# A change to a kernel

A Trainium2 kernel in raw Bass. Each change is traced through the code before it is run; then its result is given, and at the end why.

## The inputs

From the reference program:

~~~python
D_MODEL = 1024
BATCH = 1
SEQ = 256
DEPTH = 1
DEC_BATCH = 8
DEC_SEQ = 16
PAST_LEN = 128
CHUNK = 64
Q_BLOCK = 128
N_MEM = 256
H_R = 4
DK_R = 64
DV_R = 128
ROPE_BASE = 10000.0
H_F = 8
D_F = 64
H_M = 4
D_M = 128
N_BRANCH = 3
N_GROUPS = 4
E_PER_GROUP = 8
D_EXPERT = 256
TOP_K = 2
EPS = 1e-6
RQK_W = H_R * DK_R
RV_W = H_R * DV_R
FOX_W = H_F * D_F
MEM_W = H_M * D_M
GATE_W = N_BRANCH * D_MODEL
SPLIT_SIZES = (RQK_W, RQK_W, RV_W, RV_W, FOX_W, FOX_W, FOX_W, H_F, MEM_W, GATE_W)
SPLIT_POINTS = tuple(sum(SPLIT_SIZES[:i + 1]) for i in range(len(SPLIT_SIZES) - 1))
N_IN = sum(SPLIT_SIZES)
kernel_name = 'hybrid_retention_fox_hmoe_stream_step'
F32 = jnp.float32
~~~

The reference program's inputs, by name, type and shape:

~~~text
x_prompt: float32 [1, 256, 1024]
x_sample: float32 [8, 16, 1024]
state_ret: float32 [1, 8, 4, 64, 128]
cache_fox_k: float32 [1, 8, 128, 8, 64]
cache_fox_v: float32 [1, 8, 128, 8, 64]
cache_fox_logf: float32 [1, 8, 128, 8]
cache_mem_k: float32 [1, 8, 256, 4, 128]
cache_mem_v: float32 [1, 8, 256, 4, 128]
mem_prompt: float32 [1, 256, 1024]
g_norm1: float32 [1, 1024]
w_in: float32 [1, 1024, 6664]
b_forget: float32 [1, 8]
g_fox_q: float32 [1, 64]
g_fox_k: float32 [1, 64]
g_mem_q: float32 [1, 128]
g_mem_in: float32 [1, 1024]
w_mem_kv: float32 [1, 1024, 1024]
g_mem_k: float32 [1, 128]
g_ret_out: float32 [1, 128]
w_br_ret: float32 [1, 512, 1024]
w_br_fox: float32 [1, 512, 1024]
w_br_mem: float32 [1, 512, 1024]
w_out: float32 [1, 1024, 1024]
g_norm2: float32 [1, 1024]
w_route_group: float32 [1, 1024, 4]
b_route_group: float32 [1, 4]
w_route_expert: float32 [1, 1024, 32]
b_route_expert: float32 [1, 32]
w_exp_gate: float32 [1, 4, 8, 1024, 256]
w_exp_up: float32 [1, 4, 8, 1024, 256]
w_exp_down: float32 [1, 4, 8, 256, 1024]
~~~

## The kernel

This version passes the check below. Parts that the changes do not touch are left out, as marked.

~~~python
from contextlib import ExitStack
import numpy as np
import concourse.bass as bass
from concourse import mybir
ALU = mybir.AluOpType
ACT = mybir.ActivationFunctionType
F32 = mybir.dt.float32
F32R = mybir.dt.float32r
AX = mybir.AxisListType.X
P = 128
D = 1024
KT = D // P
T = 3
TOK = T * P
SEQ, NB, NI, PAST, NMEM = 256, 8, 16, 128, 256
HR, HF, HM = 4, 8, 4
NG, NE, DE = 4, 8, 256
EPS = 1e-6
BIG = 1e30
GRAN = 2 * 512
CHUNKS = ([("mem", 8, 2)] * 2 + [("in", 8, 3)] * 7 + [("gate", 8, 3)] * 6 + [("br", 4, 3)] * 6 + [("out", 8, 3)] * 2)
C_MK, C_MV, C_RQK, C_RV, C_RG, C_FQ, C_FK, C_MQ, C_FV = range(9)
C_GATE, C_BR, C_OUT = 9, 15, 21
FIRST = [sum(c[1] // 2 for c in CHUNKS[:i]) for i in range(len(CHUNKS) + 1)]
NGRAN = FIRST[-1]
RAW_SLOTS, PART_SLOTS, PIECES = 4, 3, 18
# ... lines 27 to 40 left out
CAP = P // 2
# ... lines 42 to 49 left out
N_GAIN = _at
def schedule():
    s = []
    ahead = 2
    for g in range(ahead + 1):
# ... lines 55 to 61 stand in the diff
            s.append(("split", split))
            split += 1
        s.append(("k", g))
        s.extend(prep.get(g, []))
    for c in range(C_GATE):
        for g in range(FIRST[c], FIRST[c + 1]):
            granule(g)
# ... lines 69 to 112 left out
    def turned(i, two):
        s.append(("unit_p", i))
# ... lines 115 to 290 left out
def program(nc, io):
# ... lines 292 to 295 left out
    with ctx:
        base = (nc.sbuf_base + 31) // 32 * 32
        def at(name, shape, offset, dt=F32):
            return nc.alloc_sbuf_tensor_at(name, shape, dt, offset=base + offset)
        def sem(name):
            return ctx.enter_context(nc.semaphore(name))
        KB = 1024
# ... lines 303 to 308 left out
        o_z = o_raw + 4 * GRAN * (RAW_SLOTS + 2 * PART_SLOTS)
# ... lines 310 to 317 left out
        gain = at("gain", [P, N_GAIN], o_gain)
# ... lines 319 to 322 left out
        def gn(name):
            a, n = GAIN[name]
            return gain[:, a:a + n]
        used = [0]
        def sm(n):
            a = used[0]
            used[0] += n
# ... lines 330 to 336 stand in the diff
        zf, zneg, ze, zl, logf = (sm(24) for _ in range(5))
        fq_col = sm(16)
        fq_s = sm(8)
        pick8 = sm(P)
        hs, hr = sm(24), sm(24)
        nmax, rsum, rinv = sm(2), sm(2), sm(2)
        rss, rrs = sm(T * HR), sm(T * HR)
        ss2, rstd2, newton = sm(6), sm(3), sm(24)
        hT_hi = at("hT_hi", [P, KT, TOK], o_h, F32R)
        hT_lo = at("hT_lo", [P, KT, TOK], o_h + 12 * KB, F32R)
        mT_hi = at("mT_hi", [P, KT, TOK], o_h, F32R)
        mT_lo = at("mT_lo", [P, KT, TOK], o_ot, F32R)
# ... lines 349 to 351 left out
        memT_hi = at("memT_hi", [P, KT, NMEM], o_ot, F32R)
        memT_lo = at("memT_lo", [P, KT, NMEM], o_ot + 8 * KB, F32R)
        oT = at("oT", [P, 12, TOK], o_ot)
        oT_hi = at("oT_hi", [P, 12, TOK], o_turned, F32R)
        oT_lo = at("oT_lo", [P, 12, TOK], o_ot, F32R)
        h2T = at("h2T", [P, KT, TOK], o_z + 96 * KB)
        qtab = at("qtab", [P, HR, P], o_ot + 6 * KB)
        dtab = at("dtab", [P, HR, 256], o_ot + 14 * KB)
        raw = at("raw", [P, RAW_SLOTS, GRAN], o_raw)
        w_hi = at("w_hi", [P, PART_SLOTS, GRAN], o_raw + 4 * GRAN * RAW_SLOTS, F32R)
# ... lines 362 to 370 stand in the diff
        fqT = at("fqT", [P, 4, TOK], o_turned + 6 * KB)
        fkT = at("fkT", [P, 4, TOK], o_turned + 12 * KB)
        mqT = at("mqT", [P, 4, TOK], o_turned + 18 * KB)
        mkT = at("mkT", [P, 4, NMEM], o_turned + 24 * KB)
        NF_ROWS = P
        nf_p = at("nf_p", [P, 256], o_sums, F32R)
        nf_hi, nf_lo = nf_p[0:8, :], nf_p[32:40, :]
# ... lines 378 to 406 left out
        xs = at("xs", [P, 2, KT, 256], o_raw)
# ... lines 408 to 428 left out
        ov_h2T = at("ov_h2T", [P, KT, TOK], o_raw)
# ... lines 430 to 442 left out
        x2_kept = nc.dram_tensor("x2_kept", [P, T, D], F32, kind="Internal").ap()
        ps = ctx.enter_context(nc.psum_tensor("banks", [P, 8, 512], F32))
        s_xT_ffw, s_xtok_gain, s_const_logc = (sem(n) for n in ("s_xT_ffw", "s_xtok_gain", "s_const_logc"))
        s_memT = [sem(f"s_memT{i}") for i in range(2)]
        s_ret_in, s_x2, s_route_in, s_y = (sem(n) for n in ("s_ret_in", "s_x2", "s_route_in", "s_y"))
        s_out, s_fk_out, s_state_out, hi_ready, lo_ready, gran_used, ss_ready = (sem(n) for n in ("s_out", "s_fk_out", "s_state_out", "hi_ready", "lo_ready", "gran_used", "ss_ready"))
        rstd_ready, act_hi, act_lo, acc_evac, post_done, sq_ready, hr_ready, ff_ready = (sem(n) for n in ("rstd_ready", "act_hi", "act_lo", "acc_evac", "post_done", "sq_ready", "hr_ready", "ff_ready"))
        zneg_ready, ln_ready, logf_ready, turn_ready, even_turned, odd_turned, sums_fqs_ready, sums_evac = (sem(n) for n in ("zneg_ready", "ln_ready", "logf_ready", "turn_ready", "even_turned", "odd_turned", "sums_fqs_ready", "sums_evac"))
        fqs_ready, qdup_ready, kmask_ready, ret_s, ret_m, ret_q, ret_o = (sem(n) for n in ("fqs_ready", "qdup_ready", "kmask_ready", "ret_s", "ret_m", "ret_q", "ret_o"))
# ... lines 452 to 458 stand in the diff
        rows_ready, rows_out, xhi_ready, xparts_ready, pick_ready, gather_done, xs_even, xs_odd, gu_ready = (sem(n) for n in ("rows_ready", "rows_out", "xhi_ready", "xparts_ready", "pick_ready", "gather_done", "xs_even", "xs_odd", "gu_ready"))
        pick_group, compact_done, info_done, info_out, xg_hi_ready, xg_lo_ready = (sem(n) for n in ("pick_group", "compact_done", "info_done", "info_out", "xg_hi_ready", "xg_lo_ready"))
        s_xrow = [sem(f"s_xrow{i}") for i in range(2)]
        silu_ready, h_ready, hT_ready, hT_evac, dn_ready, yhi_ready, ylo_ready, back_ready = (sem(n) for n in ("silu_ready", "h_ready", "hT_ready", "hT_evac", "dn_ready", "yhi_ready", "ylo_ready", "back_ready"))
        overflow_ready, ov_x, ov_xT, ov_gu, ov_silu, ov_hd, ov_tr = (sem(n) for n in ("overflow_ready", "ov_x", "ov_xT", "ov_gu", "ov_silu", "ov_hd", "ov_tr"))
        ov_hTe, ov_down, ov_acc = (sem(n) for n in ("ov_hTe", "ov_down", "ov_acc"))
        ov_w = [sem(f"ov_w{i}") for i in range(2)]
        sc_ready, acc_done, dve_step, pool_step = (sem(n) for n in ("sc_ready", "acc_done", "dve_step", "pool_step"))
        raw_in = [sem(f"raw_in{i}") for i in range(RAW_SLOTS)]
        foxc_in = [sem(f"foxc_in{i}") for i in range(4)]
        mem_or_second_k = memk_in = [sem(f"mem_or_second_k{i}") for i in range(2)]
        mem_or_second_v = memv_in = [sem(f"mem_or_second_v{i}") for i in range(2)]
        tile_evac = [sem(f"tile_evac{t}") for t in range(2)]
        zeros_and_new, sums_hi, sums_lo = sem("zeros_and_new"), sem("sums_hi"), sem("sums_lo")
        gu_half, ot_hi, ot_lo = sem("gu_half"), sem("ot_hi"), sem("ot_lo")
        piece_in = [sem(f"piece_in{i}") for i in range(PIECES)]
        class Chain:
            def __init__(self, eng, s):
                self.eng, self.s, self.n = eng, s, 0
            def __call__(self, ins):
                self.n += 1
# ... lines 480 to 485 stand in the diff
            return (mem_or_second_k if c % 6 // 2 == 1 else mem_or_second_v)[c % 2]
        def wait_second(pe, c):
# ... lines 488 to 501 left out
        def bank_of(c, t):
            if c < C_GATE:
                return ((0, 1), (2, 3), (4, 5, 6), (7, 0, 1), (2, 3, 4), (5, 6, 7), (0, 1, 2), (3, 4, 5), (0, 1, 2))[c][t]
            if c < C_BR + 4:
                return t
            return 3 * ((c - C_BR + 1) % 2) + t
# ... lines 508 to 526 left out
        TURN_BANK = [6, 7, 6, 7, 6, 7, 3, 4]
# ... lines 528 to 544 left out
        NORMS = {C_MK: (mk[:, :, :], 8, P, "mem_k", 0), C_FQ: (fq, 24, 64, "fox_q", 1), C_FK: (fk, 24, 64, "fox_k", 2), C_MQ: (mq, 12, P, "mem_q", 3)}
# ... lines 546 to 554 left out
        def turn_out(eng, copy, i):
# ... lines 556 to 559 left out
            scale = {"fq": 64 ** -0.5, "mq": P ** -0.5}.get(name, 1.0)
# ... lines 561 to 685 left out
        def _(sp):
            def load(dst, src, s):
                sp.dma_start(dst, src).then_inc(s, 16)
# ... lines 689 to 695 stand in the diff
                if c >= PIECES:
                    old = c - PIECES
                    sp.wait_ge((gu_half, gu_ready, dn_ready)[old % 6 // 2], old // 6 + (1 if old % 6 // 2 else 2))
                load(piece[c % PIECES][:, :], io["wexp"][e, :, 2048 * part:2048 * part + 2048], piece_in[c % PIECES])
            def load_half(c, half):
                part, e, old = c % 6 // 2, 2 * (c // 6) + c % 2, c - PIECES
                sp.wait_ge((gu_half, gu_ready, dn_ready)[old % 6 // 2], old // 6 + (1 if old % 6 // 2 else 2))
                src = io["wexp"][e, :, 2048 * part:2048 * part + 2048]
                dst, s = piece[c % PIECES], second_in(c) if half else piece_in[c % PIECES]
                if part == 1:
                    load(dst[:, 1024 * half:1024 * half + 1024], src[:, 1024 * half:1024 * half + 1024], s)
# ... lines 707 to 721 stand in the diff
                    granule(i + RAW_SLOTS)
                    early = i - FIRST[C_BR + 3] + 1
                    if early == 5:
                        sp.wait_ge(br_add, 6)
                    if 1 <= early < 6:
# ... lines 727 to 737 stand in the diff
                        load(logc, io["logc"], s_const_logc)
                elif kind == "post" and i == C_MV:
                    sp.wait_ge(gran_used, FIRST[2])
                    sp.wait_ge(ss_ready, 5)
                    sp.wait_ge(act_lo, 17)
                    load(qtab[:, :, :], io["qtab"], s_ret_in)
                    load(dtab[:, :, :], io["dtab"], s_ret_in)
                elif kind == "forget":
                    sp.wait_ge(ff_ready, 1)
                    load(state[:, :, :, :], io["state"], s_ret_in)
                elif kind == "mem_caches":
                    sp.wait_ge(gran_used, FIRST[C_BR])
# ... lines 750 to 753 left out
                elif kind == "unit_v" and units[i][0] == "foxs" and units[i][1] == NB - 1:
                    sp.wait_ge(u_v, i + 1)
                    for b in range(2, 4):
                        load(memv[b][:, :], io["memc"][b, :, 1024:2048], memv_in[b // 2])
                elif kind == "unit_v" and units[i][0] == "mems" and units[i][1] < 2:
                    a = units[i][1]
                    sp.wait_ge(u_v, i + 1)
                    for b in (2 * a + 4, 2 * a + 5):
                        load(memv[b % 4][:, :], io["memc"][b, :, 1024:2048], memv_in[b // 2 % 2])
                elif kind == "unit_s" and units[i][0] == "mems" and units[i][1] < 2:
                    a = units[i][1]
                    sp.wait_ge(u_s, i + 1)
# ... lines 766 to 787 left out
            for c in range(12, 6 * PAIRS):
# ... lines 789 to 791 left out
                if c in (PIECES, PIECES + 1):
                    if c == PIECES:
                        for half in range(2):
                            sp.wait_ge(gu_half, half + 1)
                            cols = slice(1024 * half, 1024 * half + 1024)
# ... lines 797 to 805 left out
            with if_overflow(sp):
                sp.wait_ge(dn_ready, PAIRS + 1)
# ... lines 808 to 810 left out
                with sp.Fori(0, NG * NE // 2 - 1) as i:
                    for b in range(2):
                        sp.wait_ge(ov_down, 12 * i + 6 * b + 6)
                        load(wgu_o[b][:, :], io["wexp"][bass.ds(2 * i + b + 2, 1)].rearrange("a p c -> p (a c)"), ov_w[b])
                sp.wait_ge(s_y, 16 * NG + 16)
                load(ov_rows[:, :, :], io["y"], s_x2)
                sp.wait_ge(ov_acc, 6 * NG * NE + 1)
                sp.dma_start(io["y"], ov_y[:, :, :]).then_inc(s_x2, 16)
                sp.wait_ge(s_x2, 128)
            with sp.Else():
                pass
            sp.wait_ge(s_y, 16 * NG + 16)
        @block.scalar
        def _(act):
# ... lines 825 to 835 stand in the diff
                elif kind == "norm1":
# ... lines 837 to 843 stand in the diff
                elif kind == "split":
                    act.wait_ge(raw_in[i % RAW_SLOTS], 16 * (i // RAW_SLOTS + 1))
                    if i >= PART_SLOTS:
# ... lines 847 to 854 stand in the diff
                    act.wait_ge(rstd_ready, 1)
                    act.wait_ge(gran_used, FIRST[i + 1])
# ... lines 857 to 876 left out
                    for t in range(CHUNKS[i][2]):
                        sc = rstd[:, 3 + t:4 + t] if i < C_RQK else rstd[:, t:t + 1]
                        last = t == CHUNKS[i][2] - 1
                        act.activation(dst[:, t, :], ps[:, bank_of(i, t), :], f, scale=sc).then_inc(acc_evac if last else tile_evac[t], 1)
                elif kind == "forget":
                    act.wait_ge(ff_ready, 1)
                    act.activation(ffT[0:16, :], ps[0:16, 6, 0:TOK], ACT.Copy).then_inc(ff_ready, 1)
# ... lines 884 to 941 left out
                elif kind == "unit_o":
# ... lines 943 to 945 left out
                    if what == "foxs":
                        cols = slice(SEQ + a * NI, SEQ + (a + 1) * NI)
                        for hl in range(2):
                            half = slice(64 * hl, 64 * hl + 64)
# ... lines 950 to 957 left out
                elif kind == "parts":
# ... lines 959 to 965 left out
                    act.activation(oT_hi[:, i, :], oT[:, i, :], ACT.Copy).then_inc(ot_hi, 1)
# ... lines 967 to 969 left out
                elif kind == "turn_merged":
                    for j in range(4 * i, 4 * i + 4):
                        act.wait_ge(mt_ready, j + 1)
                        act.activation(mT_hi[:, j, :], ps[:, MERGED_BANK[j], 0:TOK], ACT.Copy).then_inc(mt_hi, 1)
# ... lines 974 to 978 left out
                            act.wait_ge(ss2_ready, 3 * i + t)
                        act.activation(sq_scratch[:, :], x2[:, t, 512 * i:512 * i + 512], ACT.Square, accum_out=ss2[:, 3 * i + t:3 * i + t + 1]).then_inc(ss2_ready, 1)
# ... lines 981 to 991 stand in the diff
                    if i == 1:
                        for t in range(T):
                            act.wait_ge(xlo_psum, t + 1)
                            act.activation(x_lo[i][t][:, :], ps[:, t, :], ACT.Copy).then_inc(xparts_ready, 1)
            for what, a, j, bank, _ in moe:
# ... lines 997 to 1000 left out
                elif what == "compact":
                    act.wait_ge(compact_done, j + 1)
                    act.wait_ge(info_out, 1)
                    act.activation(xg_hi[:, 512 * j:512 * j + 512], ps[:, bank, :], ACT.Copy, scale=r_mine[:, 5:6]).then_inc(xg_hi_ready, 1)
                elif what == "rows":
# ... lines 1006 to 1009 left out
                    act.activation(slotrow[a % 2][:, :, :], ps[:, bank, :].rearrange("p (n c) -> p n c", n=4), ACT.Copy).then_inc(rows_out, 1)
                elif what == "split_rows":
# ... lines 1012 to 1014 left out
                    for n in range(2):
                        cols = slice(512 * n, 512 * n + 512)
                        act.activation(xg_hi[:, cols], xrow[a % 2][:, cols], ACT.Copy, scale=r_mine[:, 5:6]).then_inc(xg_hi_ready, 1)
                elif what == "gather" and j % 2 == 0:
                    act.wait_ge(gather_done, 4 * a + j + 1)
                    if a >= 2:
# ... lines 1021 to 1032 stand in the diff
                    act.wait_ge(gu_ready, a + 1)
                    if a:
                        act.wait_ge(h_ready, a)
                    act.activation(act_g[:, :], ps[:, 2 + a % 2, 0:DE], ACT.Silu).then_inc(silu_ready, 1)
                elif what == "y_out":
                    act.wait_ge(sc_ready, 2 * a)
                    for n in range(2):
                        act.wait_ge(dn_ready, a + (n if a == PAIRS - 1 else 0) + 1)
                        act.activation(y_hi[:, 512 * n:512 * n + 512], ps[:, 5 + n, :], ACT.Copy).then_inc(yhi_ready, 1)
            with if_overflow(act):
                act.wait_ge(acc_done, 2 * NG + 2)
                for t in range(T):
                    ins = act.activation(ov_diag[:, t, :], ident, ACT.Copy, scale=rstd2[:, t:t + 1])
# ... lines 1046 to 1052 stand in the diff
                        act.activation(ov_g[:, t, :], ps[:, t, 0:DE], ACT.Silu).then_inc(ov_silu, 1)
                    for t in range(T):
                        act.wait_ge(ov_tr, 3 * e + t + 1)
                        act.activation(ov_hT[:, t, :], ps[:, 3 + t, 0:DE], ACT.Copy).then_inc(ov_hTe, 1)
# ... lines 1057 to 1059 left out
        def _(dve):
            chain = Chain(dve, dve_step)
            for kind, *arg in steps:
# ... lines 1063 to 1073 stand in the diff
                    dve.tensor_tensor(ffw_lo, ffw.rearrange("p (k n) -> p k n", n=8), ffw_hi.bitcast(F32), ALU.subtract).then_inc(act_lo, 1)
                elif kind == "norm1":
                    dve.wait_ge(ss_ready, 5)
                    chain(dve.tensor_scalar(ss, ss, 1.0 / D, EPS, ALU.mult, ALU.add))
                    rsqrt(dve, chain, rstd, ss, 5).then_inc(rstd_ready, 1)
# ... lines 1079 to 1086 stand in the diff
                elif kind == "post" and i in NORMS:
                    _, rows, n, g, order = NORMS[i]
                    dve.wait_ge(sq_ready, order + 1)
                    chain(dve.tensor_reduce(hs[:, 0:rows], zq[:, 0:rows * n].rearrange("p (r n) -> p r n", n=n), AX, ALU.add))
                    chain(dve.tensor_scalar(hs[:, 0:rows], hs[:, 0:rows], 1.0 / n, EPS, ALU.mult, ALU.add))
                    if order:
                        dve.wait_ge(post_done, POSTED[last_norm[order - 1]])
# ... lines 1094 to 1100 stand in the diff
                    dve.scalar_tensor_tensor(zneg, zf, -1.0, zf, ALU.mult, ALU.min).then_inc(zneg_ready, 1)
                    dve.wait_ge(ln_ready, 2)
# ... lines 1103 to 1107 left out
                elif kind == "decay_sums":
                    dve.wait_ge(sums_fqs_ready, 1)
                    dve.tensor_tensor(pick8, ps[:, 4, P:256], cst("ownbatch"), ALU.mult).then_inc(zeros_and_new, 1)
# ... lines 1111 to 1177 left out
                elif kind == "merge":
# ... lines 1179 to 1181 left out
                    for t in range(T):
                        dve.tensor_tensor(z[:, GATE_SLOT[c], t, :], ps[:, bank_of(i, t), :], z[:, GATE_SLOT[c], t, :], ALU.mult).then_inc(br_mul, 1)
# ... lines 1184 to 1194 left out
                elif kind == "turn_merged":
                    for j in range(4 * i, 4 * i + 4):
                        dve.wait_ge(mt_hi, j + 1)
                        dve.tensor_tensor(mT_lo[:, j, :], ps[:, MERGED_BANK[j], 0:TOK], mT_hi[:, j, :].bitcast(F32), ALU.subtract).then_inc(mt_evac, 1)
                elif kind == "residual":
# ... lines 1200 to 1203 left out
                    for t in range(T):
# ... lines 1205 to 1207 left out
                            dve.wait_ge(gran_used, FIRST[C_OUT + i + 1])
                        dve.tensor_tensor(x2[:, t, 512 * i:512 * i + 512], ps[:, bank_of(C_OUT + i, t), :], x2[:, t, 512 * i:512 * i + 512], ALU.add).then_inc(x2_ready, 1)
# ... lines 1210 to 1216 stand in the diff
                    chain(dve.tensor_scalar(ss2[:, 0:T], ss2[:, 0:T], 1.0 / D, EPS, ALU.mult, ALU.add))
                    rsqrt(dve, chain, rstd2, ss2[:, 0:T], T).then_inc(rstd2_ready, 1)
# ... lines 1219 to 1225 left out
            for what, a, j, bank, _ in moe:
# ... lines 1227 to 1237 left out
                elif what == "compact_low":
                    dve.wait_ge(xg_hi_ready, j + 1)
                    cols = slice(512 * j, 512 * j + 512)
                    dve.scalar_tensor_tensor(xg_lo[:, cols], ps[:, bank, :], r_mine[:, 5:6], xg_hi[:, cols].bitcast(F32), ALU.mult, ALU.subtract).then_inc(xg_lo_ready, 1)
# ... lines 1242 to 1263 left out
                elif what == "split_rows":
                    for n in range(2):
                        dve.wait_ge(xg_hi_ready, 2 * a + n + 1)
                        cols = slice(512 * n, 512 * n + 512)
                        dve.scalar_tensor_tensor(xg_lo[:, cols], xrow[a % 2][:, cols], r_mine[:, 5:6], xg_hi[:, cols].bitcast(F32), ALU.mult, ALU.subtract).then_inc(xg_lo_ready, 1)
                elif what == "pick_half":
                    dve.wait_ge(info_out, 2)
                    cols = slice(P * j, P * j + P)
                    chain(dve.tensor_scalar(pick[:, cols], cst2("iota1")[:, cols], r_mine[:, 0:1], None, ALU.is_equal))
                    dve.scalar_tensor_tensor(pick[:, cols], cst2("iota1")[:, cols], r_mine[:, 1:2], pick[:, cols].bitcast(F32), ALU.is_equal, ALU.add).then_inc(pick_ready, 1)
# ... lines 1274 to 1280 stand in the diff
                    dve.wait_ge(gather_done, 4 * a)
                    dve.wait_ge(info_out, a // 2 + 3)
# ... lines 1283 to 1285 left out
                elif what == "gather_out" and j % 2 == 1:
                    dve.wait_ge(gather_done, 4 * a + j + 1)
                    if a >= 2:
# ... lines 1289 to 1295 stand in the diff
                elif what == "slot_weight":
                    rows = slotrow[a // 4 % 2][:, :, :]
# ... lines 1298 to 1302 left out
                elif what == "y_out":
                    for n in range(2):
                        dve.wait_ge(yhi_ready, 2 * a + n + 1)
                        cols = slice(512 * n, 512 * n + 512)
                        dve.tensor_tensor(y_lo[:, cols], ps[:, 5 + n, :], y_hi[:, cols].bitcast(F32), ALU.subtract).then_inc(ylo_ready, 1)
                elif what == "acc_out":
                    if a:
                        dve.wait_ge(s_xrow[a % 2], 16 * rows_fetched(a))
                    for n in range(2):
                        dve.wait_ge(sc_ready, 8 * a + 7 + n)
                        cols = slice(512 * n, 512 * n + 512)
                        dve.tensor_tensor(xrow[a % 2][:, cols], ps[:, n, :], xrow[a % 2][:, cols], ALU.add).then_inc(acc_done, 1)
# ... lines 1315 to 1325 left out
            with if_overflow(dve):
                dve.wait_ge(acc_done, 2 * NG + 2)
                chain(dve.memset(ov_y[:, :, :], 0.0))
                with dve.Fori(0, NG * NE) as e:
# ... lines 1330 to 1334 left out
                    for j in range(6):
                        t, n = divmod(j, 2)
                        cols = slice(512 * n, 512 * n + 512)
                        dve.wait_ge(ov_down, 6 * e + j + 1)
                        dve.tensor_tensor(ov_y[:, t, cols], ps[:, j, :], ov_y[:, t, cols], ALU.add).then_inc(ov_acc, 1)
# ... lines 1340 to 1345 left out
        def _(pool):
# ... lines 1347 to 1349 left out
            pool.memset(nf_p[:, :].bitcast(F32), 0.0).then_inc(zeros_and_new, 1)
            for kind, *arg in steps:
                i = arg[0] if arg else 0
                if kind == "post":
# ... lines 1354 to 1356 left out
                    if i in NORMS:
                        rows_ap, rows, n, g, order = NORMS[i]
                        x = rows_ap.rearrange("p t (h n) -> p (t h) n", n=n)
                        sq = zq[:, 0:rows * n].rearrange("p (r n) -> p r n", n=n)
                        if order:
# ... lines 1362 to 1368 stand in the diff
                            pool.wait_ge(post_done, POSTED[i])
                            store(io["mem_k"], mk[:, :, :], s_out)
# ... lines 1371 to 1423 left out
                elif kind == "unit_s" and i + 1 < NU:
                    what, a, t = units[i + 1]
                    if what == "foxs":
                        if a >= 2:
                            pool.wait_ge(u_s, i)
                        cols = slice(SEQ + a * NI, SEQ + (a + 1) * NI)
# ... lines 1430 to 1433 left out
                        for hl in range(2):
                            half = slice(64 * hl, 64 * hl + 64)
# ... lines 1436 to 1461 left out
                    pool.tensor_copy(before_b[:, :], cst2("before"))
# ... lines 1463 to 1465 left out
            for what, a, j, bank, _ in moe:
# ... lines 1467 to 1484 left out
                elif what == "rows_in":
# ... lines 1486 to 1489 left out
                    pool.indirect_dma_start(xrow[a % 2][:, :], None, y_rows, bass.IndirectOffsetOnAxis(ap=r_rows[:, 2 * a:2 * a + 1], axis=0),
                                            bounds_check=TOK - 1, oob_is_err=False).then_inc(s_xrow[a % 2], 16)
                elif what == "rows_back":
# ... lines 1493 to 1497 left out
                    for n in range(2) if a + 1 == NG else ():
                        pool.wait_ge(acc_done, 2 * a + 3 + n)
                        pool.indirect_dma_start(y_halves, bass.IndirectOffsetOnAxis(ap=r_halves[:, n:n + 1], axis=0), xrow[a % 2][:, 512 * n:512 * n + 512], None,
                                                bounds_check=2 * TOK - 1, oob_is_err=False).then_inc(s_y, 16)
                    if a + 1 < NG:
                        pool.indirect_dma_start(y_rows, bass.IndirectOffsetOnAxis(ap=r_rows[:, 2 * a + 1:2 * a + 2], axis=0), xrow[a % 2][:, :], None,
                                                bounds_check=TOK - 1, oob_is_err=False).then_inc(s_y, 16)
# ... lines 1505 to 1507 left out
        def _(pe):
            mm = nc.tensor.matmul
            def parts(out, xh, xl, wh, wl, start, stop):
                mm(out, xh, wh, start=start, stop=False, skip_group_check=True)
                mm(out, xh, wl, start=False, stop=False, skip_group_check=True)
                return mm(out, xl, wh, start=False, stop=stop, skip_group_check=True)
            def token_ranks(part, c0, n, out):
                kw = dict(skip_group_check=True)
# ... lines 1516 to 1519 left out
                        mm(ps[:, 6, out[t]:out[t] + n], before_b[:, :] if u == t else ones_b[:, :], taken_b[:, NR * u + c0:NR * u + c0 + n], start=u == 0, stop=u == t, **kw)
                for u in range(T):
# ... lines 1522 to 1527 stand in the diff
                mm(ps[:, t, :], neg_ident[:, :], x_hi[1][t][:, :], start=False, stop=True, skip_group_check=True).then_inc(xlo_psum, 1)
            for kind, *arg in steps:
                i = arg[0] if arg else 0
                if kind in ("k", "k2"):
                    c = chunk_of[i]
                    what, kt, nt = CHUNKS[c]
                    if i == FIRST[c]:
# ... lines 1535 to 1540 stand in the diff
                        pe.wait_ge(ot_lo, 4 * ((c - C_BR) // 2) + 2 * (i - FIRST[c]) + 2)
# ... lines 1542 to 1548 stand in the diff
                        for t in range(nt):
                            tok = slice(t * P, t * P + P)
                            acc = ps[:, bank_of(c, t), :]
                            if first:
                                wait_bank(pe, c, t)
# ... lines 1554 to 1560 stand in the diff
                        ins.then_inc(gran_used, 1)
                elif kind == "forget":
                    pe.wait_ge(act_lo, 2 * KT + 1)
                    pe.wait_ge(acc_evac, C_FQ + 1)
                    for k in range(KT):
                        both = ffw_parts[:, k, :, :].rearrange("p s n -> p (s n)")
                        for x in (hT_hi, hT_lo):
                            ins = mm(ps[0:16, 6, 0:TOK], both, x[:, k, :], start=k == 0 and x is hT_hi, stop=k == KT - 1 and x is hT_lo, skip_group_check=True)
# ... lines 1569 to 1609 left out
                elif kind == "ret_s" and i % 2 == 0:
# ... lines 1611 to 1614 left out
                    for o, n, k0, q0 in ((0, 256, 0, 0), (256, P, P, P), (384, P, SEQ, SEQ)):
                        for hl in range(2):
                            half = slice(64 * hl, 64 * hl + 64)
# ... lines 1618 to 1644 left out
                elif kind == "ret_state":
# ... lines 1646 to 1655 left out
                    for h in range(HR):
                        half = slice(64 * (h % 2), 64 * (h % 2) + 64)
# ... lines 1658 to 1661 left out
                elif kind == "unit_S":
                    what, a, t = units[i]
                    bank = ps[:, 3 + i % 2, :]
# ... lines 1665 to 1669 left out
                    if what == "foxp":
                        n = keys(i)
                        for hl in range(2):
                            half = slice(64 * hl, 64 * hl + 64)
# ... lines 1674 to 1709 left out
                elif kind == "unit_v":
# ... lines 1711 to 1713 left out
                    bank = ps[:, 6 + g % 2, :]
# ... lines 1715 to 1813 left out
            for what, a, j, b0, old in moe:
# ... lines 1815 to 1858 left out
                elif what in ("gu", "gu_rest"):
                    half = what == "gu_rest"
# ... lines 1861 to 1944 left out
def constants():
# ... lines 1946 to 1968 left out
    scale = 64 ** -0.5
# ... lines 1970 to 1988 left out
    first = np.concatenate([CAP * (np.arange(32) % NE), P * np.arange(NG)]) + 1
    caps = np.concatenate([np.full(32, CAP), np.full(NG, P)])
    for name, x in (("before", (p[None, :] > p[:, None]).astype(float)), ("iota1", np.tile(np.arange(512) + 1, (P, 1))),
                    ("slot", P * np.arange(4)[None, :] + p[:, None] + 1), ("token_row", T * p[:, None] + np.arange(T)[None, :] + 1),
                    ("first_slot", np.tile(first, (P, T))), ("caps", np.tile(caps, (P, T)))):
# ... lines 1994 to 1999 left out
def kernel(**inputs):
# ... lines 2001 to 2005 left out
    mem = g["mem_prompt"].reshape(NMEM, D)
    def by_token(a, t):
        return c(a.reshape(t, P, -1).transpose(1, 0, 2))
    def turned(a):
        return c(a.reshape(-1, KT, P).transpose(2, 1, 0))
    def granules(w):
        k, n = w.shape
        return w.reshape(k // 256, 2, P, n // 512, 512).transpose(3, 0, 2, 1, 4).reshape(-1, P, GRAN)
# ... lines 2014 to 2016 left out
    parts = [w[:, cut[i]:cut[i + 1]] for i in range(10)]
    wff = parts[7]
    win = np.concatenate(parts[:6] + [parts[8], parts[6], parts[9]], axis=1)
# ... lines 2020 to 2026 stand in the diff
    foxc = np.concatenate([fk, g["cache_fox_v"][0].reshape(NB, P, 512)], axis=2)
    mkc = g["cache_mem_k"][0].transpose(0, 3, 2, 1).reshape(NB, P, 1024)
    mvc = g["cache_mem_v"][0].reshape(NB, 2, P, 512).transpose(0, 2, 1, 3).reshape(NB, P, 1024)
# ... lines 2030 to 2036 stand in the diff
        "foxc": c(foxc), "memc": c(np.concatenate([mkc, mvc], axis=2)),
        "wr": c(np.concatenate([g["w_route_group"][0], g["w_route_expert"][0]], axis=1).reshape(KT, P, 36).transpose(1, 0, 2)),
        "wexp": c(np.concatenate([gu, dn], axis=2)),
    }
    nc = bacc.Bacc("TRN2", target_bir_lowering=False, num_devices=1)
    io = {k: nc.dram_tensor(f"in_{k}", v.shape, mybir.dt.from_np(v.dtype), kind="ExternalInput").ap() for k, v in arrays.items()}
# ... lines 2043 to 2045 left out
    o = {k: np.asarray(r[f"out_{k}"]).reshape(s) for k, s in OUTS}
    def rows(a):
        return a.transpose(1, 0, 2).reshape(a.shape[0] * a.shape[1], -1)
# ... lines 2049 to 2056 left out
~~~

## The check

Each version is built for the chip and then run in the instruction-level simulator with its race detector on. The run must end, and the outputs must be finite and agree with the reference within bounds. A version can fail by a data race, a semaphore race, a deadlock, NaN or inf, wrong values, a read of memory that it has not written, or a refusal by the build. The simulator fills memory that was never written with NaN and refuses most reads of bytes that still belong to an earlier tile. The race detector takes semaphore waits and drains, with what follows from them, as order. Queue order serves between TensorE's matmuls and transposes, except in the row-tile case below; on another engine it does not order a compute instruction's write after an earlier compute instruction's read, whatever the distance. It also counts as data races, when nothing orders them, two engines on one PSUM bank and 32-partition quadrant, reads included; two matmuls from different row tiles of one tiling mode into one bank and quadrant; and two Pool instructions in which different Q7 cores both read or both write the same 16 partitions, the cores being counted from each operand's start partition. A wait on an engine's compute instruction covers its earlier compute instructions. Most reads of SBUF or PSUM bytes last written under another tensor's name are refused, padding included.

## Change 1, to the kernel above

~~~diff
--- before.py
+++ after.py
@@ -55,7 +55,7 @@
         s += [("prep_mem", 2 * g), ("prep_mem", 2 * g + 1), ("split", g)]
     s += [("prep_mem", 6), ("prep_mem", 7)]
     split = ahead + 1
-    prep = {1: [("prep_x", k) for k in range(3)], 2: [("prep_x", k) for k in range(3, 6)], 3: [("prep_x", 6), ("prep_x", 7), ("prep_ff",)], 9: [("norm1",)]}
+    prep = {4: [("prep_x", k) for k in range(3)], 5: [("prep_x", k) for k in range(3, 6)], 6: [("prep_x", 6), ("prep_x", 7), ("prep_ff",)], 9: [("norm1",)]}
     def granule(g):
         nonlocal split
         while split < min(g + 1 + ahead, NGRAN):
@@ -330,7 +330,7 @@
             assert used[0] <= 560
             return small[:, a:a + n]
         ident = cst("ident")
-        gk = sm(24)
+        gk = sm(KT)
         ss, rstd = sm(5), sm(5)
         logc = sm(2 * NB * HF)
         ffw = logc[:, 0:8 * KT]
@@ -362,9 +362,11 @@
         w_lo = at("w_lo", [P, PART_SLOTS, GRAN], o_raw + 4 * GRAN * (RAW_SLOTS + PART_SLOTS), F32R)
         z = at("z", [P, 7, T, 512], o_z)
         xT = at("xT", [P, KT, TOK], o_z)
-        memT = at("memT", [P, KT, NMEM], o_z + 12 * KB)
-        xtok = at("xtok", [P, T, D], o_z + 20 * KB)
-        memtok = at("memtok", [P, 2, D], o_z + 32 * KB)
+        opening = at("opening", [P, 2 * KT + KT // 2 * NMEM], o_z + 12 * KB)
+        gk_in = opening[:, 0:2 * KT]
+        memT = at("memT", [P, KT, NMEM], o_z + 12 * KB + 8 * KT)
+        xtok = at("xtok", [P, T, D], o_z + 20 * KB + 8 * KT)
+        memtok = at("memtok", [P, 2, D], o_z + 32 * KB + 8 * KT)
         mk = at("mk", [P, 2, 512], o_mkv)
         mv = at("mv", [P, 2, 512], o_mkv + 4 * KB)
         rqkT = at("rqkT", [P, 4, TOK], o_turned)
@@ -452,7 +454,6 @@
         ret_sq, ret_rows, ret_t, ret_te, st_ready, st_done, qb_tables_ready = (sem(n) for n in ("ret_sq", "ret_rows", "ret_t", "ret_te", "st_ready", "st_done", "qb_tables_ready"))
         u_s, u_max, u_exp, u_p, u_T, u_Te, u_v, u_oe = (sem(n) for n in ("u_s", "u_max", "u_exp", "u_p", "u_T", "u_Te", "u_v", "u_oe"))
         o_copied, o_turned_back = sem("o_copied"), sem("o_turned_back")
-        second_half_in = sem("second_half_in")
         out_tile, xlo_psum = sem("out_tile"), sem("xlo_psum")
         gate_ready, br_mul, br_add, mt_ready, mt_hi, mt_evac, x2_ready, ss2_ready, rstd2_ready = (sem(n) for n in ("gate_ready", "br_mul", "br_add", "mt_ready", "mt_hi", "mt_evac", "x2_ready", "ss2_ready", "rstd2_ready"))
         x2t_lg_ready, x2t_even, x2t_odd, route_in, route_exp, taken_ready, rank_ready, info_in = (sem(n) for n in ("x2t_lg_ready", "x2t_even", "x2t_odd", "route_in", "route_exp", "taken_ready", "rank_ready", "info_in"))
@@ -480,6 +481,8 @@
                 ins.then_inc(self.s, 1)
                 self.eng.wait_ge(self.s, self.n)
         I32 = mybir.dt.int32
+        def low_of(g):
+            return g + 3 if g else 2
         def piece_of(e, part):
             return 6 * (e // 2) + 2 * part + e % 2
         def second_in(c):
@@ -689,7 +692,7 @@
             def granule(g):
                 old = g - RAW_SLOTS
                 if old >= 0:
-                    sp.wait_ge(lo_ready, old + 2)
+                    sp.wait_ge(lo_ready, low_of(old))
                 load(raw[:, g % RAW_SLOTS, :], io["wstream"][g], raw_in[g % RAW_SLOTS])
             def load_piece(c):
                 pair, part, e = c // 6, c % 6 // 2, 2 * (c // 6) + c % 2
@@ -707,15 +710,12 @@
                 else:
                     cols = slice(512 * half, 512 * half + 512)
                     load(dst[:, :].rearrange("p (f d) -> p f d", f=2)[:, :, cols], src.rearrange("p (f d) -> p f d", f=2)[:, :, cols], s)
-            load(gk, io["gk"], s_memT[0])
-            load(memT[:, 0:2, :], io["memT"][:, 0:2, :], s_memT[0])
-            load(raw[:, 0, 0:512], io["wstream"][0, :, 0:512], raw_in[0])
-            load(raw[:, 0, 512:1024], io["wstream"][0, :, 512:1024], second_half_in)
-            load(memT[:, 2:8, :], io["memT"][:, 2:8, :], s_memT[1])
-            for g in range(1, RAW_SLOTS):
+            load(opening[:, :], io["opening"], s_memT[0])
+            granule(0)
+            granule(1)
+            load(memT[:, 4:8, :], io["memT"], s_memT[1])
+            for g in range(2, RAW_SLOTS):
                 granule(g)
-            load(xT[:, :, :], io["xT"], s_xT_ffw)
-            load(ffw, io["ffw"], s_xT_ffw)
             for kind, *arg in steps:
                 i = arg[0] if arg else 0
                 if kind == "k" and i + RAW_SLOTS < NGRAN:
@@ -727,11 +727,15 @@
                         load_piece(early)
                     elif early == 6:
                         load(x2[:, :, :], io["xtok"], s_x2)
-                    if i == 3:
+                    if i == 1:
+                        load(xT[:, :, :], io["xT"], s_xT_ffw)
+                        load(ffw, io["ffw"], s_xT_ffw)
+                    elif i == 3:
                         load(memtok[:, :, :], io["memtok"], s_memT[1])
                     elif i == 4:
                         load(xtok[:, :, :], io["xtok"], s_xtok_gain)
                         load(gain[:, :], io["gain"], s_xtok_gain)
+                        load(gk, io["gk"], s_xtok_gain)
                     elif i == 9:
                         load(const[:, :], io["const"], s_const_logc)
                         sp.wait_ge(act_lo, 2 * KT + 1)
@@ -825,11 +829,11 @@
             for kind, *arg in steps:
                 i = arg[0] if arg else 0
                 if kind == "prep_mem":
-                    act.wait_ge(s_memT[min(i // 2, 1)], 16 if i >= 2 else 32)
-                    act.activation(memT_hi[:, i, :], memT[:, i, :], ACT.Copy, scale=gk[:, 8 + i:9 + i]).then_inc(act_hi, 1)
+                    act.wait_ge(s_memT[i // 4], 16)
+                    act.activation(memT_hi[:, i, :], memT[:, i, :], ACT.Copy, scale=gk_in[:, 8 + i:9 + i]).then_inc(act_hi, 1)
                 elif kind == "prep_x":
                     act.wait_ge(s_xT_ffw, 32)
-                    act.activation(hT_hi[:, i, :], xT[:, i, :], ACT.Copy, scale=gk[:, i:i + 1]).then_inc(act_hi, 1)
+                    act.activation(hT_hi[:, i, :], xT[:, i, :], ACT.Copy, scale=gk_in[:, i:i + 1]).then_inc(act_hi, 1)
                 elif kind == "prep_ff":
                     act.wait_ge(s_xT_ffw, 32)
                     act.activation(ffw_hi, ffw.rearrange("p (k n) -> p k n", n=8), ACT.Copy).then_inc(act_hi, 1)
@@ -837,7 +841,7 @@
                     act.wait_ge(s_memT[1], 32)
                     for t in range(2):
                         act.activation(scratch[:, t, :], memtok[:, t, :], ACT.Square, accum_out=ss[:, 3 + t:4 + t]).then_inc(ss_ready, 1)
-                    act.wait_ge(s_xtok_gain, 32)
+                    act.wait_ge(s_xtok_gain, 48)
                     for t in range(T):
                         act.wait_ge(ss_ready, 1 + t)
                         act.activation(scratch[:, t % 2, :], xtok[:, t, :], ACT.Square, accum_out=ss[:, t:t + 1]).then_inc(ss_ready, 1)
@@ -847,8 +851,11 @@
                         act.wait_ge(gran_used, i - PART_SLOTS + 1)
                     if i == 0:
                         act.activation(w_hi[:, 0, 0:512], raw[:, 0, 0:512], ACT.Copy).then_inc(hi_ready, 1)
-                        act.wait_ge(second_half_in, 16)
                         act.activation(w_hi[:, 0, 512:1024], raw[:, 0, 512:1024], ACT.Copy).then_inc(hi_ready, 1)
+                    elif i == 1:
+                        for half in range(2):
+                            cols = slice(512 * half, 512 * half + 512)
+                            act.activation(w_hi[:, 1, cols], raw[:, 1, cols], ACT.Copy).then_inc(hi_ready, 1)
                     else:
                         act.activation(w_hi[:, i % PART_SLOTS, :], raw[:, i % RAW_SLOTS, :], ACT.Copy).then_inc(hi_ready, 1)
                 elif kind == "evac":
@@ -981,11 +988,11 @@
                 elif kind == "turn_x2":
                     for j in range(4 * i + 1, 4 * i + 4, 2):
                         act.wait_ge(x2t_lg_ready, j + 1)
-                        act.activation(h2T[:, j, :], ps[:, TURN_BANK[j], 0:TOK], ACT.Copy, scale=gk[:, 16 + j:17 + j]).then_inc(x2t_odd, 1)
+                        act.activation(h2T[:, j, :], ps[:, TURN_BANK[j], 0:TOK], ACT.Copy, scale=gk[:, j:j + 1]).then_inc(x2t_odd, 1)
                 elif kind == "x_parts":
                     if i == 0:
                         act.activation(neg_ident[:, :], ident, ACT.Copy, scale=-1.0)
-                        act.wait_ge(lo_ready, NGRAN)
+                        act.wait_ge(lo_ready, low_of(NGRAN - 2))
                     act.wait_ge(x2_ready, T * i + T)
                     for t in range(T):
                         act.activation(x_hi[i][t][:, :], x2[:, t, 512 * i:512 * i + 512], ACT.Copy).then_inc(xhi_ready, 1)
@@ -1021,12 +1028,12 @@
                         act.wait_ge(gu_ready, 2 * (a - 1))
                     for k2 in range(2):
                         k = 2 * j + k2
-                        ins = act.activation(xs[:, a % 2, k, :], ps[:, bank, 256 * k2:256 * k2 + 256], ACT.Copy, scale=gk[:, 16 + k:17 + k])
+                        ins = act.activation(xs[:, a % 2, k, :], ps[:, bank, 256 * k2:256 * k2 + 256], ACT.Copy, scale=gk[:, k:k + 1])
                     ins.then_inc(xs_even, 1)
                 elif what == "gather_half" and j == 0:
                     act.wait_ge(gather_done, 2 * a + j + 1)
                     for k in range(4):
-                        ins = act.activation(xs[:, 0, k, P * a:P * a + P], ps[:, bank, P * k:P * k + P], ACT.Copy, scale=gk[:, 16 + k:17 + k])
+                        ins = act.activation(xs[:, 0, k, P * a:P * a + P], ps[:, bank, P * k:P * k + P], ACT.Copy, scale=gk[:, k:k + 1])
                         if k % 2:
                             ins.then_inc(xs_even, 1)
                 elif what == "silu":
@@ -1046,7 +1053,7 @@
                 ins.then_inc(xhi_ready, 1)
                 for k in range(KT):
                     act.wait_ge(ov_x, k + 1)
-                    act.activation(ov_h2T[:, k, :], ps[:, k, 0:TOK], ACT.Copy, scale=gk[:, 16 + k:17 + k]).then_inc(ov_xT, 1)
+                    act.activation(ov_h2T[:, k, :], ps[:, k, 0:TOK], ACT.Copy, scale=gk[:, k:k + 1]).then_inc(ov_xT, 1)
                 with act.Fori(0, NG * NE) as e:
                     for t in range(T):
                         act.wait_ge(ov_gu, 3 * e + t + 1)
@@ -1063,11 +1070,11 @@
                 i = arg[0] if arg else 0
                 if kind == "prep_mem":
                     dve.wait_ge(act_hi, i + 1)
-                    dve.scalar_tensor_tensor(memT_lo[:, i, :], memT[:, i, :], gk[:, 8 + i:9 + i], memT_hi[:, i, :].bitcast(F32),
+                    dve.scalar_tensor_tensor(memT_lo[:, i, :], memT[:, i, :], gk_in[:, 8 + i:9 + i], memT_hi[:, i, :].bitcast(F32),
                                              ALU.mult, ALU.subtract).then_inc(act_lo, 1)
                 elif kind == "prep_x":
                     dve.wait_ge(act_hi, KT + i + 1)
-                    dve.scalar_tensor_tensor(hT_lo[:, i, :], xT[:, i, :], gk[:, i:i + 1], hT_hi[:, i, :].bitcast(F32),
+                    dve.scalar_tensor_tensor(hT_lo[:, i, :], xT[:, i, :], gk_in[:, i:i + 1], hT_hi[:, i, :].bitcast(F32),
                                              ALU.mult, ALU.subtract).then_inc(act_lo, 1)
                 elif kind == "prep_ff":
                     dve.wait_ge(act_hi, 2 * KT + 1)
@@ -1079,8 +1086,8 @@
                 elif kind == "split":
                     if i >= PART_SLOTS:
                         dve.wait_ge(gran_used, i - PART_SLOTS + 1)
-                    for half in range(2) if i == 0 else (None,):
-                        dve.wait_ge(hi_ready, 1 if half == 0 else i + 2)
+                    for half in range(2) if i < 2 else (None,):
+                        dve.wait_ge(hi_ready, low_of(i) - (half == 0))
                         cols = slice(0, 1024) if half is None else slice(512 * half, 512 * half + 512)
                         dve.tensor_tensor(w_lo[:, i % PART_SLOTS, cols], raw[:, i % RAW_SLOTS, cols], w_hi[:, i % PART_SLOTS, cols].bitcast(F32),
                                           ALU.subtract).then_inc(lo_ready, 1)
@@ -1094,7 +1101,7 @@
                     rsqrt(dve, chain, hr[:, 0:rows], hs[:, 0:rows], rows).then_inc(hr_ready, 1)
                 elif kind == "forget_turn":
                     dve.wait_ge(ff_ready, 3)
-                    dve.wait_ge(s_xtok_gain, 32)
+                    dve.wait_ge(s_xtok_gain, 48)
                     for t in range(T):
                         ins = dve.scalar_tensor_tensor(zf[:, 8 * t:8 * t + 8], ps[:, 6, TOK + 8 * t:TOK + 8 * t + 8], rstd[:, t:t + 1], gn("forget"), ALU.mult, ALU.add)
                     chain(ins)
@@ -1210,7 +1217,7 @@
                 elif kind == "turn_x2":
                     for j in range(4 * i, 4 * i + 4, 2):
                         dve.wait_ge(x2t_lg_ready, j + 1)
-                        dve.tensor_scalar(h2T[:, j, :], ps[:, TURN_BANK[j], 0:TOK], gk[:, 16 + j:17 + j], None, ALU.mult).then_inc(x2t_even, 1)
+                        dve.tensor_scalar(h2T[:, j, :], ps[:, TURN_BANK[j], 0:TOK], gk[:, j:j + 1], None, ALU.mult).then_inc(x2t_even, 1)
                 elif kind == "norm2":
                     dve.wait_ge(ss2_ready, 2 * T)
                     chain(dve.tensor_tensor(ss2[:, 0:T], ss2[:, 0:T], ss2[:, T:2 * T], ALU.add))
@@ -1274,7 +1281,7 @@
                 elif what == "gather_half" and j == 1:
                     dve.wait_ge(gather_done, 2 * a + j + 1)
                     for k in range(4, KT):
-                        ins = dve.tensor_scalar(xs[:, 0, k, P * a:P * a + P], ps[:, bank, P * (k - 4):P * (k - 4) + P], gk[:, 16 + k:17 + k], None, ALU.mult)
+                        ins = dve.tensor_scalar(xs[:, 0, k, P * a:P * a + P], ps[:, bank, P * (k - 4):P * (k - 4) + P], gk[:, k:k + 1], None, ALU.mult)
                         if k % 2:
                             ins.then_inc(xs_odd, 1)
                 elif what == "pick":
@@ -1289,7 +1296,7 @@
                         dve.wait_ge(gu_ready, 2 * (a - 1))
                     for k2 in range(2):
                         k = 2 * j + k2
-                        ins = dve.tensor_scalar(xs[:, a % 2, k, :], ps[:, bank, 256 * k2:256 * k2 + 256], gk[:, 16 + k:17 + k], None, ALU.mult)
+                        ins = dve.tensor_scalar(xs[:, a % 2, k, :], ps[:, bank, 256 * k2:256 * k2 + 256], gk[:, k:k + 1], None, ALU.mult)
                     ins.then_inc(xs_odd, 1)
                 elif what == "gu_rest" and a == 1:
                     overflow_weights(dve, chain)
@@ -1362,7 +1369,7 @@
                             pool.wait_ge(hr_ready, order)
                         pool.tensor_tensor(sq, x, x, ALU.mult).then_inc(sq_ready, 1)
                         pool.wait_ge(hr_ready, order + 1)
-                        pool.wait_ge(s_xtok_gain, 32)
+                        pool.wait_ge(s_xtok_gain, 48)
                         chain(pool.tensor_tensor(x, x, hr[:, 0:rows].unsqueeze(2).to_broadcast([P, rows, n]), ALU.mult))
                         pool.tensor_tensor(x, x, gn(g).unsqueeze(1).to_broadcast([P, rows, n]), ALU.mult).then_inc(post_done, 1)
                         if i == C_MK:
@@ -1522,6 +1529,9 @@
                     ins = mm(ps[0:1, 7, c0:c0 + n], ones_b[:, 0:1], taken_b[:, NR * u + c0:NR * u + c0 + n], start=u == 0, stop=u == 2, **kw)
                 ins.then_inc(rank_ready, 1)
             halved = {a[0] for k, *a in steps if k == "k2"}
+            pe.wait_ge(zeros_and_new, 1)
+            for _ in range(26):
+                mm(ps[:, 7, 0:256], nf_p[:, 0:P], nf_p[:, :], start=True, stop=True, skip_group_check=True)
             def second_low(t):
                 pe.wait_ge(xhi_ready, T + t + 1)
                 mm(ps[:, t, :], ident, x2[:, t, 512:1024], start=True, stop=False, skip_group_check=True)
@@ -1535,6 +1545,11 @@
                         if c == C_BR + 4:
                             pe.wait_ge(u_exp, NU)
                             pe.wait_ge(u_Te, NU)
+                    if i == 0:
+                        pe.wait_ge(act_hi, 2)
+                        pe.wait_ge(hi_ready, 1)
+                        for t in range(nt):
+                            mm(ps[:, bank_of(0, t), :], memT_hi[:, 0, t * P:t * P + P], w_hi[:, 0, 0:512], start=True, stop=False, skip_group_check=True)
                     if c in (0, C_RQK):
                         pe.wait_ge(act_lo, (KT if c else 0) + 2 * (i - FIRST[c]) + 2)
                     if what == "br":
@@ -1542,7 +1557,7 @@
                     if what == "out":
                         pe.wait_ge(mt_evac, max(4 * (c - C_OUT) + 4, 2 * (i - FIRST[c]) + 2))
                     for kk in ((0,) if kind == "k" else (1,)) if i in halved else range(2):
-                        pe.wait_ge(lo_ready, 1 if i == 0 and kk == 0 else i + 2)
+                        pe.wait_ge(lo_ready, low_of(i) - (i < 2 and kk == 0))
                         k = 2 * (i - FIRST[c]) + kk
                         first, last = k == 0, k == kt - 1
                         cols = slice(512 * kk, 512 * kk + 512)
@@ -1554,7 +1569,11 @@
                             xh, xl = {"mem": (memT_hi, memT_lo), "br": (oT_hi, oT_lo), "out": (mT_hi, mT_lo)}.get(what, (hT_hi, hT_lo))
                             j = 4 * ((c - C_BR) // 2) + k if what == "br" else k
                             w = i % PART_SLOTS
-                            ins = parts(acc, xh[:, j, tok], xl[:, j, tok], w_hi[:, w, cols], w_lo[:, w, cols], first, last)
+                            if i == 0 and kk == 0:
+                                mm(acc, xh[:, j, tok], w_lo[:, w, cols], start=False, stop=False, skip_group_check=True)
+                                ins = mm(acc, xl[:, j, tok], w_hi[:, w, cols], start=False, stop=last, skip_group_check=True)
+                            else:
+                                ins = parts(acc, xh[:, j, tok], xl[:, j, tok], w_hi[:, w, cols], w_lo[:, w, cols], first, last)
                             if what == "out" and last and t < 2:
                                 ins.then_inc(out_tile, 1)
                     if kind == "k2" or i not in halved:
@@ -2020,7 +2039,8 @@
     stream = [granules(g["w_mem_kv"][0]), granules(win), granules(g["w_br_ret"][0]), granules(g["w_br_fox"][0]), granules(g["w_br_mem"][0]),
               granules(g["w_out"][0])]
     const2, const, dtab, qtab = constants()
-    gk = np.concatenate([g[n].reshape(KT, P).T for n in ("g_norm1", "g_mem_in", "g_norm2")], axis=1)
+    by_feature = [g[n].reshape(KT, P).T for n in ("g_norm1", "g_mem_in", "g_norm2")]
+    memT = turned(mem)
     gain = np.concatenate([g["g_fox_q"][0], g["g_fox_k"][0], g["g_mem_q"][0], g["g_mem_k"][0], g["g_ret_out"][0], g["b_forget"][0],
                            g["b_route_group"][0], g["b_route_expert"][0]])
     fk = g["cache_fox_k"][0].transpose(0, 2, 3, 1).reshape(NB, 4, P, P).transpose(0, 2, 1, 3).reshape(NB, P, 512)
@@ -2030,7 +2050,8 @@
     gu = np.concatenate([g["w_exp_gate"].reshape(32, KT, P, DE), g["w_exp_up"].reshape(32, KT, P, DE)], axis=3).transpose(0, 2, 1, 3).reshape(32, P, 4096)
     dn = g["w_exp_down"].reshape(32, 2, P, D).transpose(0, 2, 1, 3).reshape(32, P, 2048)
     arrays = {
-        "xT": turned(x), "xtok": by_token(x, T), "memT": turned(mem), "memtok": by_token(mem, 2), "gk": c(gk), "gain": c(np.tile(gain, (P, 1))),
+        "xT": turned(x), "xtok": by_token(x, T), "memT": c(memT[:, 4:]), "memtok": by_token(mem, 2), "gk": c(by_feature[2]),
+        "opening": c(np.concatenate(by_feature[:2] + [memT[:, :4].reshape(P, -1)], axis=1)), "gain": c(np.tile(gain, (P, 1))),
         "const": const, "const2": const2, "dtab": dtab, "qtab": qtab, "ffw": c(wff.reshape(KT, P, 8).transpose(1, 0, 2).reshape(P, 64)),
         "logc": c(np.tile(g["cache_fox_logf"][0].transpose(1, 0, 2).reshape(P, 64), (1, 2))), "wstream": c(np.concatenate(stream)),
         "state": c(g["state_ret"][0].reshape(4, 2, HR, 64, P).transpose(1, 3, 0, 2, 4).reshape(P, 4, HR, P)),
~~~

### Trace

1. The diff, hunk by hunk.
- `prep`: prep_x moves from granules 1–3 to 4–6.
- `gk` shrinks from 24 to 8 columns of `small`.
- New tensor `opening` [P, 1040] at `o_z + 12 KB`. `gk_in` is a slice of it. `memT`, `xtok` and `memtok` shift by 64 bytes.
- `second_half_in` is removed, and `low_of` is added for `lo_ready` counts.
- SP: `opening` is loaded on `s_memT[0]`; `memT[:, 4:8]` on `s_memT[1]`; granules 0 and 1 come early; xT and ffw load at k 1; gk loads at k 4 on `s_xtok_gain`.
- ACT and DVE: prep uses `gk_in`; the gain waits become 48; split 1 is halved; norm2 gains use `gk[:, k:k+1]`.
- Pool: the gain wait becomes 48.
- PE: 26 warm-up matmuls into bank 7; high products of granule 0 are issued early; low waits use `low_of`.
- Host: `opening`, the half-size `memT` and the `gk` arrays.

2. Addresses. 8*KT = 64 bytes, equal to the 16 columns of `gk_in`. `opening` is 4160 bytes, spanning 12288 to 16448 past o_z. `memT` starts at 12352 and is 8192 bytes, ending at 20544 = 20 KB + 64, where `xtok` starts. `xtok` ends at 32 KB + 64. `memtok` ends at 40 KB + 64 = 41024, below the 43008 bytes of `z`. Thus `memT[:, 0:4, :]`, bytes 12352 to 16448, is exactly the tail of `opening`. The numbers agree, so the data is geometrically right.

3. Host arrangement. `by_feature[:2]` gives norm1 in columns 0–7 and mem_in in 8–15, matching `gk_in[:, i:i+1]` and `gk_in[:, 8+i:9+i]`. `memT[:, :4].reshape(P, -1)` gives 1024 columns, so the source is [P, 1040]. `memT[:, 4:]` is [P, 4, 256], matching the second destination. `by_feature[2]` is [P, 8], matching the new `gk`. Values are right.

4. Semaphores of the opening loads. Prep_mem 0–3 waits `s_memT[0]` for 16, the sole increment. Prep_mem 4–7 waits `s_memT[1]` for 16, while memtok later adds 16 more. Could memtok's partial increments meet the wait for 16? At k 3, SP first runs `granule(7)`, waiting `lo_ready` for low_of(3) = 6. DVE reaches split 3 after prep_mem 7 in the step order, and that follows ACT's prep_mem 7 through act_hi. The memT load has then been consumed. Closed.

5. `lo_ready` counts. Split 0 gives 1 and 2, split 1 gives 3 and 4, split 2 gives 5, split 3 gives 6. `low_of` gives 2, 4, 5, 6: correct. DVE's waits on `hi_ready` are `low_of(i) - (half == 0)` = 1, 2, 3, 4, 5, matching ACT's increments. PE waits 1 then 2 for granule 0, 3 then 4 for granule 1, and 5 for granule 2. The last granule is NGRAN-1, giving NGRAN+2. x_parts formerly waited NGRAN, the old count of granule NGRAN-2; it now waits NGRAN+1, the same granule. Closed.

6. Removed `second_half_in`. Granule 0 is now one load on `raw_in[0]`, and split 0 waits for 16 there before both halves, so the removed wait is covered.

7. xT. It is loaded at k 1 after `lo_ready` 4. Prep_x 0 is attached to granule 4 and waits `s_xT_ffw` for 32. SP's path to k 1 needs only splits 0 and 1, issued before prep_x. At C_RQK, PE waits `act_lo` for KT+2, which prep_x supplies before granule 8. No cycle appears.

8. Norm gains. The three loads xtok, gain and gk total 48, and the visible waits are all 48, the full count. The `gk` readers at turn_x2 and later come after ACT's norm1 wait and DVE's forget_turn wait on the same queues. Closed.

9. PE warm-up. It waits `zeros_and_new` for 1, Pool's memset of the whole of `nf_p`. DVE's pick8 increment comes only after `sums_fqs_ready`, far later in the steps, so it cannot meet the wait. Operands are F32R SBUF [P, 128] and [P, 256]; the output is 256 fp32 columns of one bank. Each has start=True, and bank 7's next printed chunk use is C_RV, also by PE. The ordering of the later `nf_hi` and `nf_lo` writers is in lines left out.

10. Early high products of granule 0. PE waits `act_hi` 2 and `hi_ready` 1, then starts banks 0 and 1 with the first 512 columns. After `lo_ready` 1 and `act_lo` 2, the other two products use start=False on the same banks. No other start clears them, since the warm-up was in bank 7. The Trainium skill's PSUM page says matmul writes land in issue order and a matmul without first_mm adds where the bit is set, so the sum holds.

11. Who writes the bytes of `memT` under its own name? SP writes `opening[:, :]`, and afterwards only `memT[:, 4:8, :]`. ACT's first step is prep_mem 0: `act.activation(memT_hi[:, i, :], memT[:, i, :], ...)`, reading `memT[:, 0, :]`. Those bytes were last written under `opening`. Is `memT` a view of `opening`, as `gk_in` is? No: it is a separate `at("memT", ...)`, an `alloc_sbuf_tensor_at` with its own name. The check refuses most reads of bytes last written under another tensor's name. The old load `load(memT[:, 0:2, :], ...)` wrote under the right name and has been removed. No other writer appears before prep_mem 0. The later halves 4–7 are written as `memT`; 0–3 are not.

12. Same test for neighbours. `gk_in` is sliced from `opening`, so its name matches. `xtok` and `memtok` are loaded under their own names. `nf_p` slices are one tensor. Only `memT[:, 0:4, :]` is exposed, through both ACT and DVE.

13. Weighing. Counts, waits, banks and values agree. The name mismatch lies on the first ACT compute instruction of the kernel and occurs on every schedule. The forecast is a refused read at prep_mem 0, of `memT` bytes that still belong to `opening`.

Verdict before the run: it reads memory that it has not written, or goes out of bounds (chance of passing: 8 in 100).

### Result

The version read memory that it had not written, or went out of bounds.

~~~text
RuntimeError: Attempt to read data for sbuf tensor memT_79 (id: 36) accessed memory that's potentially conflicting with
  - opening_78 (line 299, 
~~~

## Trying a fix

Step 11 already finds this fault. The message's `memT_79` (id: 36) is the `memT` read by `prep_mem` 0, and `opening_78` (line 299, where the message is cut) is the tensor whose load wrote those bytes. The repair tried here reads blocks 0 to 3 through `opening` on both engines and keeps `memT` to blocks 4 to 7.

~~~diff
--- before.py
+++ after.py
@@ -365,5 +365,9 @@
         opening = at("opening", [P, 2 * KT + KT // 2 * NMEM], o_z + 12 * KB)
         gk_in = opening[:, 0:2 * KT]
-        memT = at("memT", [P, KT, NMEM], o_z + 12 * KB + 8 * KT)
+        memT = at("memT", [P, KT // 2, NMEM], o_z + 16 * KB + 8 * KT)
+        def mem_block(k):
+            if k < KT // 2:
+                return opening[:, 2 * KT + NMEM * k:2 * KT + NMEM * k + NMEM]
+            return memT[:, k - KT // 2, :]
         xtok = at("xtok", [P, T, D], o_z + 20 * KB + 8 * KT)
         memtok = at("memtok", [P, 2, D], o_z + 32 * KB + 8 * KT)
@@ -714,5 +718,5 @@
             granule(0)
             granule(1)
-            load(memT[:, 4:8, :], io["memT"], s_memT[1])
+            load(memT[:, :, :], io["memT"], s_memT[1])
             for g in range(2, RAW_SLOTS):
                 granule(g)
@@ -831,5 +835,5 @@
                 if kind == "prep_mem":
                     act.wait_ge(s_memT[i // 4], 16)
-                    act.activation(memT_hi[:, i, :], memT[:, i, :], ACT.Copy, scale=gk_in[:, 8 + i:9 + i]).then_inc(act_hi, 1)
+                    act.activation(memT_hi[:, i, :], mem_block(i), ACT.Copy, scale=gk_in[:, 8 + i:9 + i]).then_inc(act_hi, 1)
                 elif kind == "prep_x":
                     act.wait_ge(s_xT_ffw, 32)
@@ -1071,5 +1075,5 @@
                 if kind == "prep_mem":
                     dve.wait_ge(act_hi, i + 1)
-                    dve.scalar_tensor_tensor(memT_lo[:, i, :], memT[:, i, :], gk_in[:, 8 + i:9 + i], memT_hi[:, i, :].bitcast(F32),
+                    dve.scalar_tensor_tensor(memT_lo[:, i, :], mem_block(i), gk_in[:, 8 + i:9 + i], memT_hi[:, i, :].bitcast(F32),
                                              ALU.mult, ALU.subtract).then_inc(act_lo, 1)
                 elif kind == "prep_x":
~~~

Each block is now read under the name that its load wrote. `opening` ends at byte 16448 past `o_z`; the halved `memT` starts there and ends at 20544, where `xtok` starts, so no bytes are shared and no count changes. The first fault stopped the run at its start, so it may hide another: an unordered writer of `nf_p` or bank 7 after the warm-up, or a left-out use of `memT`. The printed waits make these unlikely. Chance of passing: 83 in 100.

The patched version passed the check.

The pass confirms that reading blocks 0 to 3 through `opening` and halving `memT` cures the refused read. Instructions, addresses and order are as in the failing version, so only the check is quieted; the patched version was not run on a chip. It gives up one `memT` name over all eight blocks, and no part of the change. The message prints no reader, so `prep_mem` 0 is inferred from the order. No other printed place needs mending.

## Why change 1 failed

The rule comes from the stated check: most reads of bytes last written under another tensor's name are refused. Before the change, `load(memT[:, 0:2, :], ...)` and `load(memT[:, 2:8, :], ...)` wrote all eight blocks under the name that both engines read.

Only the checker objects: by the code, the bytes are at the right addresses, and the wait for 16 covers the load. The Trainium skill's DMA page says the full increment means the data has landed.

The trace in hindsight. Step 11 decided it, and step 2 had already shown that the addresses agree, which leaves only the name. Step 9 left the order of later `nf_hi` and `nf_lo` writers to lines left out. The failing result alone settles none of the semaphore, warm-up or early-product questions; the patched version keeps those lines and passes, so the simulator found no fault in them, which proves nothing for a chip.

To carry over. When several loads are merged into one packed buffer, check that each later reader takes a slice of that same tensor; for most reads, matching addresses and a full semaphore wait do not satisfy the checker if the reader has a separate allocation.
